# A change to a kernel

A Trainium2 kernel in Tile. Each change is traced through the code before it is run; then its result is given, and at the end why.

## The inputs

From the reference program:

~~~python
D_MODEL = 1024
BATCH = 1
SEQ = 512
DEPTH = 2
GRID_W = 64
CTX_LEN = 256
N_EVEN = (DEPTH + 1) // 2
N_ODD = DEPTH // 2
HEAD_DIM = 64
ATTN_HEADS = (D_MODEL // 2) // HEAD_DIM
ATTN_KV_HEADS = ATTN_HEADS // 4
ATTN_GROUP = ATTN_HEADS // ATTN_KV_HEADS
WINDOW = 128
ATTN_BLOCK = 128
ROPE_BASE = 10000.0
HGRN_EXPAND = 128
HGRN_WIDTH = D_MODEL // 2
HGRN_HEADS = HGRN_WIDTH // HGRN_EXPAND
HGRN_DK = HGRN_EXPAND
HGRN_DV = HGRN_EXPAND
CHUNK = 64
RET_HEADS = 4
RET_DK = D_MODEL // RET_HEADS
RET_DV = 2 * RET_DK
RET_BASE = 10000.0
FFN_HIDDEN = -(-8 * D_MODEL // (3 * 256)) * 256
A_Q = ATTN_HEADS * HEAD_DIM
A_KV = ATTN_KV_HEADS * HEAD_DIM
EVEN_PARTS = (('a_q', A_Q), ('a_k', A_KV), ('a_v', A_KV), ('b_q', HGRN_WIDTH), ('b_ff', HGRN_WIDTH),
              ('b_fb', HGRN_WIDTH), ('b_i', HGRN_WIDTH), ('b_g', HGRN_WIDTH))
EVEN_IN = A_Q + 2 * A_KV + 5 * HGRN_WIDTH
EVEN_OUT = A_Q + HGRN_HEADS * HGRN_DV
ODD_OUT = RET_HEADS * RET_DV
EPS = 1e-6
def setup_inputs(seed=0):
    out = dict(first_inputs(seed))
    for name, value in second_inputs(seed + 1).items():
        if name != "x":
            out[name + "_2"] = value
    return out
def setup_inputs(seed=0):
    import zlib
    import numpy as np
    out = dict(_drawn_inputs(seed))
    spreads = {}
    factors = {'norm_g': 3.002,
     'attn_qk_norm_g': 8.0,
     'attn_sink': 8.0,
     'hgrn_out_norm_g': 8.0,
     'hgrn_lb': 8.0,
     'conv_dw_b_2': 11.458,
     'conv_ln_b_2': 20.404,
     'diff_lambda_k2_2': 11.322,
     'post_mix_w_2': 4.056,
     'pre_mlp_w_2': 3.759,
     'post_mlp_w_2': 4.194,
     'conv_ln_w_2': 7.074,
     'diff_lambda_k1_2': 3.797,
     'diff_subln_w_2': 5.852,
     'delta_norm_w_2': 8.0}
    for name, (base, spread) in spreads.items():
        noise = np.random.default_rng([zlib.crc32(name.encode()), seed]).standard_normal(out[name].shape)
        drawn = base * np.exp(spread * noise) if base else spread * noise
        out[name] = jnp.asarray(drawn.astype(out[name].dtype))
    for name, factor in factors.items():
        out[name] = (out[name] * factor).astype(out[name].dtype)
    return out
~~~

## The kernel

This version passes the check below. Parts that the changes do not touch are left out, as marked.

~~~python
import math
from contextlib import ExitStack
import numpy as np
import concourse.bass as bass
import concourse.tile as tile
from concourse import mybir
F32 = mybir.dt.float32
F32R = mybir.dt.float32r
U32 = mybir.dt.uint32
I32 = mybir.dt.int32
AF = mybir.ActivationFunctionType
ALU = mybir.AluOpType
AX = mybir.AxisListType
PSUM = bass.MemoryType.PSUM
P = 128
D = 1024
KT = 8
SEQ = 512
CTX = 256
FFN = 2816
def shape_constants():
# ... lines 22 to 25 left out
    same = ch[:, None] == ch[None, :]
# ... lines 27 to 47 left out
    for v, w in enumerate((64, 32, 16)):
        blk = (i // w)[:, None] == (i // w)[None, :]
        if v < 2:
            hs, ht = (s % w) >= w // 2, (t % w) >= w // 2
# ... lines 52 to 57 left out
    tok = np.arange(SEQ)
# ... lines 59 to 86 left out
    dc[:, 0] = i[:, None] % 64 <= n64
    dc[:, 1] = i[:, None] % 64 >= n64
# ... lines 89 to 95 stand in the diff
    c["rrope"] = np.stack([np.cos(ang), np.sin(ang)], 1)
    lg = np.log(1.0 - 2.0 ** (-5.0 - np.arange(4)))
# ... lines 98 to 107 left out
class Kern:
    def __init__(self, tc, I, out, tap=None):
        self.tc, self.nc, self.I, self.out = tc, tc.nc, I, out
        self._tap = tap
        self.load = {"act": 0.0, "dve": 0.0, "pool": 0.0}
        self.np = 0
        self.pd = self.px = None
    def tap(self, name, ap):
        if self._tap is not None and name in self._tap:
# ... lines 117 to 121 left out
    def split(self, hi, lo, src, n, psum=False):
# ... lines 123 to 145 left out
    def sub(self, out, a, b, n, psum=False):
        self.tt(out, a, b, n, ALU.subtract, psum)
    def tt(self, out, a, b, n, op, psum=False):
        nc = self.nc
        e = self.pick(dve=70 + 1.04 * n) if psum else self.pick(dve=70 + 1.04 * n, pool=110 + 2.2 * n)
        (nc.vector if e == "dve" else nc.gpsimd).tensor_tensor(out=out, in0=a, in1=b, op=op)
# ... lines 152 to 169 left out
    def wsplit(self, src):
        _, a, b = src.shape
        hi = self.p_whl.tile([P, 1024], F32R, tag="wh", name="wh")
        lo = self.p_whl.tile([P, 1024], F32R, tag="wl", name="wl")
# ... lines 174 to 187 left out
    def dense_tok(self, w, cols, srcs, evac, kt=KT, banks=None):
        n = sum(c[1] for c in cols)
        kk = min(kt, 1024 // n)
        kr = min(kt, 2048 // n // kk * kk)
        subs = []
        for k0 in range(0, kt, kr):
            raw = self.wload(w, cols, k0 * P, min(kr, kt - k0))
            for a in range(0, raw.shape[1], kk):
                b = min(kk, raw.shape[1] - a)
                subs.append((k0 + a, b, self.wsplit(raw[:, a:a + b])))
        if banks:
            sh, sl, _ = srcs[0]
            pss = [b() for b in banks]
            for k0, b, (wh, wl) in subs:
                for t, ps in enumerate(pss):
                    for j in range(b):
                        k = k0 + j
                        self.mm3(ps[:, :n], sh[:, k, t * P:(t + 1) * P], sl[:, k, t * P:(t + 1) * P],
                                 wh[:, j], wl[:, j], k == 0, k == kt - 1)
            for t, ps in enumerate(pss):
                evac(t, ps[:, :n])
            return
        tt = 0
        for sh, sl, m in srcs:
            for t in range(m // P):
                ps = self.psum()
                for k0, b, (wh, wl) in subs:
                    for j in range(b):
                        k = k0 + j
                        self.mm3(ps[:, :n], sh[:, k, t * P:(t + 1) * P], sl[:, k, t * P:(t + 1) * P],
                                 wh[:, j], wl[:, j], k == 0, k == kt - 1)
                evac(tt, ps[:, :n])
                tt += 1
    def banks(self, es, dense, other=0):
        self.np += 1
        self.pd = es.enter_context(self.tc.tile_pool(name=f"pd{self.np}", bufs=dense, space=PSUM))
        self.px = es.enter_context(self.tc.tile_pool(name=f"px{self.np}", bufs=other, space=PSUM)) if other else None
    def psum(self, shape=None):
# ... lines 226 to 234 left out
        mm(ps, ah, bh, start=first, stop=False)
        mm(ps, ah, bl, start=False, stop=False)
        mm(ps, al, bh, start=False, stop=last)
# ... lines 238 to 253 left out
        ps = self.psx()
# ... lines 255 to 257 left out
        nc, I = self.nc, self.I
# ... lines 259 to 283 left out
        sg = pool.tile([P, 16], F32, tag="csg", name="csg")
# ... lines 285 to 299 left out
        ps = self.psum()
# ... lines 301 to 344 left out
        tt, ts = self.nc.vector.tensor_tensor, self.nc.vector.tensor_scalar
# ... lines 346 to 354 left out
    def rstd_bcast(self, pool, tiles, n, nfeat, eps, bufs=2, gtag=None, ps=None):
        nc = self.nc
        nt = n // P
        accs = []
        for i, xk in enumerate(tiles):
            if gtag:
                sq = pool.tile([P, n], F32, tag=gtag[0], name="sq", bufs=gtag[1])
            else:
                sq = pool.tile([P, n], F32, tag=f"sa{i}" if i < 2 else "sq", name="sq", bufs=1 if i < 2 else bufs)
            nc.scalar.activation(sq, xk, AF.Square)
            if i < 2:
                accs.append(sq)
            else:
                a = accs[i % 2]
                (nc.vector, nc.gpsimd)[i % 2].tensor_tensor(out=a, in0=a, in1=sq, op=ALU.add)
        alloc = ps or self.psx
        pss = alloc()
        bmm = self.bank()
        for t in range(nt):
            for i, a in enumerate(accs):
                bmm(pss[:, t:t + 1], a[:, t * P:(t + 1) * P], self.ones[:, 0:1],
                                 start=(i == 0), stop=(i == len(accs) - 1))
        v = pool.tile([P, nt], F32, tag="nv", name="nv", bufs=2)
        nc.vector.tensor_scalar(out=v, in0=pss[:, :nt], scalar1=1.0 / nfeat, scalar2=eps, op0=ALU.mult, op1=ALU.add)
        y = pool.tile([P, nt], F32, tag="ny", name="ny", bufs=2)
        self.newton_rsqrt(pool, y, v, [P, nt], "nt")
        dg = pool.tile([P, nt, P], F32, tag=gtag[0] if gtag else "ndg", name="ndg", bufs=gtag[1] if gtag else 1)
        ps = alloc()
        for t in range(nt):
            nc.vector.tensor_scalar(out=dg[:, t], in0=self.ident, scalar1=y[:, t:t + 1], scalar2=None, op0=ALU.mult)
            nc.tensor.matmul(ps[:, t * P:(t + 1) * P], self.ones, dg[:, t], start=True, stop=True)
        return ps[:, :n]
    def norm_mod(self, pool, x, n, gs, sh, hh, hl, eps=1e-6):
        nc = self.nc
        rs = self.rstd_bcast(pool, [x[:, k, :n] for k in range(KT)], n, D, eps)
# ... lines 390 to 401 left out
        nc, I = self.nc, self.I
# ... lines 403 to 430 left out
        nc, I = self.nc, self.I
        w = I["even_w_in"][0]
        st = {}
# ... lines 434 to 439 left out
            sg = pool.tile([P, 512], F32, tag="sg", name="sg", bufs=1)
# ... lines 441 to 556 left out
        nc, I = self.nc, self.I
# ... lines 558 to 574 left out
                t = pool.tile([P, 512], F32, tag="qkv", name="qkv", bufs=2)
# ... lines 576 to 582 left out
        qk = pool.tile([P, 6, 10, 64], F32, tag="qk", name="qk")
# ... lines 584 to 590 left out
        for tt in range(6):
# ... lines 592 to 605 left out
        for tt in (4, 5, 0, 1, 2, 3):
# ... lines 607 to 612 left out
                    b = pool.tile([P, 4, 64], F32, tag="rb", name="rb", bufs=2)[:, :nh]
# ... lines 614 to 642 left out
        Pt = pool.tile([P, 4, 640], F32, tag="P", name="P", bufs=1)
# ... lines 644 to 687 left out
        tk = slice(qt * P, qt * P + P)
# ... lines 689 to 697 left out
    def swiglu(self, l, pool, srcs, targets, chunk=4):
        nc, I = self.nc, self.I
# ... lines 700 to 702 left out
        off = [0, srcs[0][2]]
# ... lines 704 to 724 left out
        def second(j0, H):
            nt = min(chunk, ntile - j0)
            hs = [(H[0][:, :, off[i]:off[i] + s[2]], H[1][:, :, off[i]:off[i] + s[2]], s[2]) for i, s in enumerate(srcs)]
            self.out_proj(wo, P * j0, nt, hs, lambda ct, i, ps: self.add_gated(targets[i][0], targets[i][1], ct, ps, ps.shape[1]))
        H = first(0)
        for j0 in range(0, ntile, chunk):
            nxt = first(j0 + chunk) if j0 + chunk < ntile else None
            second(j0, H)
            H = nxt
# ... lines 734 to 795 left out
    def ret_out(self, h, pool, A, v, g):
# ... lines 797 to 799 left out
        ps = []
# ... lines 801 to 806 left out
        rs = self.rstd_bcast(pool, ps, 512, 512, 1e-6, gtag=("t", 5))
        oh = pool.tile([P, 4, 512], F32R, tag="Ah", name="oh")
        ol = pool.tile([P, 4, 512], F32R, tag="Al", name="ol")
        for d in range(4):
            gd = g[d // 2][:, d % 2]
# ... lines 812 to 816 left out
    def layer1(self):
        tc, nc, I, x, ctx = self.tc, self.nc, self.I, self.x, self.ctx
        with ExitStack() as st:
# ... lines 820 to 823 left out
            with tc.tile_pool(name="n2", bufs=1, side="right") as p_n:
# ... lines 825 to 832 left out
            qk = self.ret_qk(0, p, a, b)
            v = self.ret_v(0, p, a, b)
            gate = self.mpart(1, 0, 2)
            for h in range(4):
# ... lines 837 to 839 left out
                if h < 3:
                    v = self.ret_v(h + 1, p, a, b)
                    qk = self.ret_qk(h + 1, p, a, b)
# ... lines 843 to 845 left out
        with ExitStack() as st:
            self.banks(st, 8)
            p_h = st.enter_context(tc.tile_pool(name="h3", bufs=1, side="right"))
            hh = p_h.tile([P, KT, 512], F32R, tag="hh", name="hh")
            hl = p_h.tile([P, KT, 512], F32R, tag="hl", name="hl")
            p_f = st.enter_context(tc.tile_pool(name="ff1", bufs=1))
# ... lines 852 to 859 left out
    def gates(self, l, pool, hsrc):
        nc, I = self.nc, self.I
# ... lines 862 to 864 left out
        hh, hl, _ = hsrc
        ps = self.psum()
        for k in range(KT):
            self.mm3(ps[:24], wh[:, k], wl[:, k], hh[:, k], hl[:, k], k == 0, k == KT - 1)
        gf = pool.tile([P, 512], F32, tag="E", name="gf", bufs=4)[:24]
        nc.vector.tensor_copy(gf, ps[:24])
        pt = self.psx()
        for tt in range(4):
            nc.tensor.transpose(pt[:, 24 * tt:24 * tt + 24], gf[:, tt * P:(tt + 1) * P], self.ident[:24, :24])
        pt3 = pt[:, :96].rearrange("p (a b) -> p a b", a=4)
        T = lambda n: pool.tile([P, 4, 12], F32, tag=n, name=n)
        beta, a, e, u, g = T("beta"), T("ga"), T("ge_"), T("gu"), T("gg")
        nc.scalar.activation(beta, pt3[:, :, 0:12], AF.Sigmoid)
# ... lines 878 to 880 left out
        bc = lambda t: t.unsqueeze(1).to_broadcast([P, 4, 12])
# ... lines 882 to 901 left out
        gc, egc, etl, beg = T("gc"), T("egc"), T("etl"), T("beg")
        for d in range(2):
            sl = slice(6 * d, 6 * d + 6)
# ... lines 905 to 908 left out
        nc.vector.tensor_tensor(out=beg, in0=beta, in1=egc, op=ALU.mult)
        gl = pool.tile([P, 3, 2, 4, 2], F32, tag="gl", name="gl")
        pg = self.psx()
        for f in range(3):
            for d in range(2):
                gb = pool.tile([P, 4, P], F32, tag="E", name="gb", bufs=4)
                src = g[:, :, 6 * d + 2 * f:6 * d + 2 * f + 2].unsqueeze(3).to_broadcast([P, 4, 2, 64])
                self.tt(gb.rearrange("p t (h a) -> p t h a", h=2), src, self.ones4, 512, ALU.mult)
                for tt in range(4):
                    o = 16 * f + 8 * d + 2 * tt
                    mm(pg[:, o:o + 2], gb[:, tt], self.dm[:, 4, 0:2], start=True, stop=True)
        nc.scalar.activation(gl.rearrange("p f a b c -> p (f a b c)"), pg[:, :48], AF.Exp)
# ... lines 921 to 931 stand in the diff
                nc.vector.scalar_tensor_tensor(out=c[:, :511], in0=ps[:, 1:], scalar=w(2), in1=c[:, :511], op0=ALU.mult, op1=ALU.add)
                nc.scalar.activation(c, c, AF.Silu)
                self.load["dve"] += 1200
                self.load["act"] += 1000
                pt = self.psf([P, 4, P])
                for tt in range(4):
                    nc.tensor.transpose(pt[:, tt], c[:, tt * P:(tt + 1) * P], self.ident)
                self.evac(tok[z].rearrange("p a b c -> p a (b c)"), pt, 512)
            return g
        for z in range(3):
            self.dense_fm(self.I["w_in_2"][l], [(1664 + 384 * z + P * f, P)], [hsrc], ev(z))
        return tok
    def delta_prep(self, l, f, pool, tok, G):
        nc = self.nc
        mm = nc.tensor.matmul
        tq, tk, tv = tok
        ss = pool.tile([P, 2, 4, 2], F32, tag="dss", name="dss")
        for z in range(2):
            sq = pool.tile([P, 4, 2, 64], F32, tag="E", name="dsq", bufs=4)
            nc.scalar.activation(sq, tok[z], AF.Square)
            nc.vector.tensor_reduce(out=ss[:, z], in_=sq, axis=AX.X, op=ALU.add)
        nc.vector.tensor_scalar(out=ss, in0=ss, scalar1=1e-6, scalar2=None, op0=ALU.add)
        y = pool.tile([P, 2, 4, 2], F32, tag="dy", name="dy")
# ... lines 955 to 957 left out
        b64 = lambda t: t.rearrange("p a b -> p (a b)").unsqueeze(2).to_broadcast([P, 8, 64])
        kq = pool.tile([P, 4, 2, P], F32, tag="kq", name="kq", bufs=2)
        for z, t in ((0, tk), (1, tq)):
# ... lines 961 to 964 left out
            self.evac(kq[:, :, z], pt, 512)
        hs = lambda d: slice(6 * d + 2 * f, 6 * d + 2 * f + 2)
        gb = lambda n, d: G[n][:, :, hs(d)].unsqueeze(3).to_broadcast([P, 4, 2, 64])
        eye = self.dmc[:, 2].unsqueeze(1).unsqueeze(1).to_broadcast([P, 4, 2, 64])
        E = {}
        new = lambda n: pool.tile([P, 4, 2, 64], F32, tag="E", name=n, bufs=4)
        for d in range(2):
            gd = new("gd")
            self.tt(gd, gb("gc", d), eye, 512, ALU.mult)
            pr = self.psx([P, 4, 2, 64])
            mm(pr, self.dm[:, 5], gd, start=True, stop=True)
            nc.vector.tensor_tensor(out=gd, in0=pr, in1=gb("gc", d), op=ALU.subtract)
            e = new("e0") if d == 0 else gd
            nc.vector.tensor_scalar(out=e, in0=gd, scalar1=0.0, scalar2=None, op0=ALU.min)
            nc.scalar.activation(e, e, AF.Exp)
            self.mul(flat(e), flat(e), self.dmc[:, d].unsqueeze(1).to_broadcast([P, 8, 64]), 512)
            E["q", d] = e
            if d == 0:
                E["k", 0] = e
                nc.vector.tensor_scalar(out=gd, in0=gd, scalar1=0.0, scalar2=None, op0=ALU.max)
                nc.scalar.activation(gd, gd, AF.Exp, scale=-1.0)
                self.mul(gd, gd, gb("beta", 0), 512)
                E["l"] = gd
            else:
                eb = new("eb")
                self.tt(eb, gb("beta", 1), eye, 512, ALU.mult)
                pr = self.psx([P, 4, 2, 64])
# ... lines 992 to 1000 stand in the diff
            for tt in range(4):
                for c in range(2):
                    cr = slice(64 * c, 64 * c + 64)
                    mm(pk[cr, :, tt], kq[r, tt, 0, cr], kq[r, tt, :, cr], start=True, stop=True)
            ev = lambda o, z, e: nc.vector.tensor_tensor(out=o[:, h], in0=pk[:, z], in1=e[:, :, h], op=ALU.mult)
            ev(L1, 0, E["l"])
            ev(KK[1], 0, E["k", 1])
            ev(KK[0], 0, E["k", 0])
# ... lines 1009 to 1037 stand in the diff
            nc.vector.tensor_tensor(out=t, in0=g[:, j + 1:, j:j + 1].to_broadcast([64, n, m]),
                                    in1=X[:, j:j + 1, :m].to_broadcast([64, n, m]), op=ALU.mult)
            nc.vector.tensor_tensor(out=X[:, j + 1:, :m], in0=X[:, j + 1:, :m], in1=t, op=ALU.subtract)
        self.load["dve"] += 25000
        nc.scalar.copy(g, X.rearrange("p a b -> p b a"))
        xd = self.p_dram.tile([2, 64, 1024], F32, tag=f"xd{l}{f}", name="xd")
        nc.sync.dma_start(xd[0], X.rearrange("p a b -> p (a b)"))
        nc.sync.dma_start(xd[1], g.rearrange("p a b -> p (a b)"))
# ... lines 1046 to 1064 stand in the diff
                s0 = 64 * c + 32 * d
                c0 = 64 * c + 32 * (1 - d)
                s_, c_ = slice(s0, s0 + 32), slice(c0, c0 + 32)
                sf, cf = slice(32 * d, 32 * d + 32), slice(32 * (1 - d), 32 * (1 - d) + 32)
                pq = self.psx([P, 2, 4, 32])
                for h in range(2):
                    for tt in range(4):
                        mm(pq[c_, h, tt], KK[s_, h, tt, cf], T[s_, 4 * h + tt], start=True, stop=True)
                if d == 0:
                    nc.vector.tensor_tensor(out=Q[c_], in0=pq[c_], in1=G["beta"][c_, :, hs].rearrange("p t h -> p h t").unsqueeze(3)
                                            .to_broadcast([32, 2, 4, 32]), op=ALU.mult)
                else:
                    nc.vector.tensor_copy(Q[c_], pq[c_])
                pz = self.psx([P, 2, 4, 32])
                for h in range(2):
                    for tt in range(4):
                        mm(pz[s_, h, tt], Q[c_, h, tt], Z[c_, 4 * h + tt, cf], start=True, stop=True)
                nc.vector.tensor_scalar(out=Z[s_, :, cf], in0=pz[s_].rearrange("p h t a -> p (h t) a"), scalar1=-1.0,
                                        scalar2=None, op0=ALU.mult)
            U = pool.tile([P, 4, 2, 64], F32, tag=f"U{d}", name="U")
# ... lines 1085 to 1103 left out
    def delta_scan(self, l, f, pool, psa, st, G):
        nc = self.nc
        mm = nc.tensor.matmul
        OI = [pool.tile([P, 4, 2, 2, 64], F32, tag=f"OI{d}", name="OI") for d in range(2)]
        kq = st["kq"]
        f2 = lambda t: t.rearrange("p a b -> p (a b)")
        for n in range(8):
            pas, vns = [None, None], [None, None]
            for d in range(2):
# ... lines 1113 to 1115 left out
                U, kd, Aq, wT = st["U"][d], st["kd"][d], st["Aq"][d], st["wT"][d]
# ... lines 1117 to 1131 left out
                if n < 7:
                    for h in range(2):
                        hr = slice(64 * h, 64 * h + 64)
                        pk = pa[hr, 128 + 64 * h:192 + 64 * h]
# ... lines 1136 to 1147 left out
    def delta_out(self, l, f, pool, OI, zd, cat, G):
        nc = self.nc
        z = pool.tile([P, 4, 2, 64], F32, tag="o2", name="zt", bufs=3)
        nc.sync.dma_start(z.rearrange("p t a b -> p t (a b)"), zd[:, :, 128 * f:128 * f + 128])
        q = [OI[d][:, :, 0] for d in range(2)]
        for d in range(2):
            b = G["egc"][:, :, 6 * d + 2 * f:6 * d + 2 * f + 2].unsqueeze(3).to_broadcast([P, 4, 2, 64])
            self.tt(q[d], q[d], b, 512, ALU.mult)
            self.tt(q[d], q[d], OI[d][:, :, 1], 512, ALU.add)
        o = pool.tile([P, 4, 2, 64], F32, tag="o2", name="oo", bufs=3)
        self.tt(o, q[0], q[1], 512, ALU.add)
        self.head_norm(pool, o, self.dnw[:, l], 1e-6, 1.0, ("o2", 3))
        self.mul(o, o, z, 512)
        self.to_feature(pool, o, cat, ("o2", 3), self.psx)
    def head_norm(self, pool, o, wrow, eps, mult, tag):
        nc = self.nc
        sq = pool.tile([P, 4, 2, 64], F32, tag=tag[0], name="hsq", bufs=tag[1])
# ... lines 1165 to 1167 left out
        nc.scalar.activation(sq, o, AF.Square)
        nc.vector.tensor_reduce(out=ss, in_=f(sq), axis=AX.X, op=ALU.add)
# ... lines 1170 to 1173 left out
        self.mul(f(o), f(o), y.unsqueeze(2).to_broadcast([P, 8, 64]), 512)
        self.mul(f(o), f(o), wrow.unsqueeze(1).to_broadcast([P, 8, 64]), 512)
    def to_feature(self, pool, o, dst, tag, ps):
        pt = ps([P, 4, P])
        for tt in range(4):
# ... lines 1179 to 1182 left out
    def conv_proj(self, l, pool, hsrc, hd):
        nc = self.nc
# ... lines 1185 to 1191 stand in the diff
                nc.vector.tensor_tensor(out=keep[0], in0=ps, in1=keep[0], op=ALU.mult)
                nc.sync.dma_start(hd[:, keep["z"]], keep[0])
# ... lines 1194 to 1196 left out
    def conv_taps(self, l, pool, hd):
        nc = self.nc
        hp = pool.tile([P, 2, 544], F32, tag="hp", name="hp")
        nc.gpsimd.memset(hp[:, :, 0:15], 0.0)
        nc.gpsimd.memset(hp[:, :, 527:544], 0.0)
        nc.sync.dma_start(hp[:, :, 15:527], hd)
        acc = pool.tile([P, 2, 512], F32, tag="cacc", name="cacc")
        for z in range(2):
            w = lambda t: self.dw[:, l, t, z:z + 1]
            a = acc[:, z]
            bias = self.vec("conv_dw_b_2", 2 * l + z, 1)
            nc.scalar.activation(a, hp[:, z, 0:512], AF.Identity, bias=bias, scale=w(0))
            for t in range(1, 31):
                v = hp[:, z, t:t + 512]
                if z == 0:
                    nc.vector.scalar_tensor_tensor(out=a, in0=v, scalar=w(t), in1=a, op0=ALU.mult, op1=ALU.add)
                else:
                    m = pool.tile([P, 512], F32, tag="cm", name="cm", bufs=2)
                    nc.scalar.activation(m, v, AF.Copy, scale=w(t))
                    nc.gpsimd.tensor_tensor(out=a, in0=a, in1=m, op=ALU.add)
        self.load["act"] += 31 * 480
        self.load["dve"] += 31 * 600
        self.load["pool"] += 31 * 1200
        return acc
    def conv_norm(self, l, pool, acc, cat):
        nc = self.nc
        pm = self.psum()
        bmm = self.bank()
        for t in range(4):
            for z in range(2):
                bmm(pm[:, t:t + 1], acc[:, z, t * P:(t + 1) * P], self.ones[:, 0:1], start=z == 0, stop=z == 1)
        mu = pool.tile([P, 4], F32, tag="cmu", name="cmu")
        nc.vector.tensor_scalar(out=mu, in0=pm[:, :4], scalar1=1.0 / 256, scalar2=None, op0=ALU.mult)
        dg = pool.tile([P, 4, P], F32, tag="cm", name="cdg", bufs=2)
        pb = self.psum()
        for t in range(4):
            nc.vector.tensor_scalar(out=dg[:, t], in0=self.ident, scalar1=mu[:, t:t + 1], scalar2=None, op0=ALU.mult)
            nc.tensor.matmul(pb[:, t * P:(t + 1) * P], self.ones, dg[:, t], start=True, stop=True)
        for z in range(2):
            nc.vector.tensor_tensor(out=acc[:, z], in0=acc[:, z], in1=pb, op=ALU.subtract)
        rs = self.rstd_bcast(pool, [acc[:, 0], acc[:, 1]], 512, 256, 1e-5, gtag=("cm", 2), ps=self.psum)
        for z in range(2):
            a = acc[:, z]
            nc.vector.scalar_tensor_tensor(out=a, in0=a, scalar=self.vec("conv_ln_w_2", 2 * l + z, 1), in1=rs, op0=ALU.mult, op1=ALU.mult)
            nc.scalar.activation(a, a, AF.Silu, bias=self.vec("conv_ln_b_2", 2 * l + z, 1))
            nc.sync.dma_start(cat[:, z], a)
    def diff_proj(self, l, pool, hsrc, qk):
        nc = self.nc
# ... lines 1245 to 1252 stand in the diff
                    self.load["act"] += 480
                    self.load["dve"] += 662
                    for g in range(4):
                        x = lo if (g % 2, g // 2)[z] else hi
                        nc.sync.dma_start(qk[f][z, g], x)
                self.dense_fm(self.I["w_in_2"][l], [(c0 + P * f, P)], [hsrc], ev)
# ... lines 1259 to 1270 stand in the diff
                for z in range(2):
                    r = 64 * h + 32 * m
                    nc.sync.dma_start(t[:, 512 * z:512 * z + 512].bitcast(F32), qk[f][z, :, r:r + 32])
                s["qk"].append(t)
            if h == 0:
                s["dv"] = pool.tile([P, 4, 2, 64], F32, tag="dv", name="dv", bufs=2)
                nc.sync.dma_start(s["dv"].rearrange("p t a b -> p t (a b)"), vd[:, :, 128 * f:128 * f + 128])
                s["o"] = pool.tile([P, 4, 2, 64], F32, tag="do", name="do", bufs=2)
            else:
                s["dv"], s["o"] = heads[hd - 1]["dv"], heads[hd - 1]["o"]
            s["sm"] = pool.tile([P, 4, 2], F32, tag="dsm", name="dsm", bufs=2)
            s["rs"] = pool.tile([P, 4, 2], F32, tag="drs", name="drs", bufs=2)
            s["mx"] = pool.tile([P, 4, 2], F32, tag="dmx", name="dmx", bufs=2)
        def scores(b):
            hd, qb = b // 4, b % 4
            if qb == 0:
                head(hd)
            s = heads[hd]
            if b % 2 == 0:
                blocks[b // 2] = (self.p_raw.tile([P, 2048], F32, tag="raw", name="dP").rearrange("p (q m c) -> p q m c", q=2, m=2),
                                  self.p_whl.tile([P, 1024], F32R, tag="wl", name="dat").bitcast(F32).rearrange("p (q k c) -> p q k c", q=2, k=4))
            pe = blocks[b // 2][0][:, b % 2]
# ... lines 1293 to 1298 left out
                nc.vector.tensor_tensor_reduce(out=pe[:, m], in0=ps, in1=s["bias"][:, o0:o0 + 512], scale=1.0, scalar=3.0e38,
                                               op0=ALU.add, op1=ALU.min, accum_out=mx)
# ... lines 1301 to 1303 left out
        def outputs(b):
            hd, qb = b // 4, b % 4
# ... lines 1306 to 1308 left out
            sm, rs = s["sm"][:, qb], s["rs"][:, qb]
# ... lines 1310 to 1322 left out
            if qb == 3:
                o = s["o"]
                nc.vector.tensor_tensor(out=o[:, :, h], in0=s["po"], in1=s["rs"][:, :, 0:1].to_broadcast([P, 4, 64]), op=ALU.mult)
                if h == 1:
                    f = hd // 2
                    self.head_norm(pool, o, self.dsw[:, l], 1e-5, 1.0 - (0.8 - 0.6 * math.exp(-0.3 * l)), ("do", 2))
                    self.to_feature(pool, o, cat[:, 2 + f], ("do", 2), self.psum)
# ... lines 1330 to 1336 left out
    def second_consts(self, pool, tmp):
        nc, I = self.nc, self.I
        r = lambda ap: ap.rearrange("l a (r p) -> (l a r) p", p=P)
        T = lambda n, s: pool.tile(s, F32, tag=n, name=n)
        self.dm = T("dm", [P, 6, P])
# ... lines 1342 to 1349 stand in the diff
            t = T(n, [P, rows])
            nc.vector.tensor_copy(t, v)
            setattr(self, n, t.rearrange("p (l t c) -> p l t c", l=2, t=3 if n == "cw" else 31))
        self.dnw = T("dnw", [P, 2, 64])
# ... lines 1354 to 1361 stand in the diff
        pr = tmp.tile([P, 2, 2, 32], F32, tag="lamp", name="lamp")
# ... lines 1363 to 1365 left out
        nc.vector.tensor_reduce(out=sm, in_=pr, axis=AX.X, op=ALU.add)
        nc.scalar.activation(sm, sm, AF.Exp)
        self.nlam = T("nlam", [P, 2])
# ... lines 1369 to 1374 left out
    def post_add(self, pool, y, w):
        nc, x = self.nc, self.x
        rs = self.rstd_bcast(pool, [y[:, k] for k in range(KT)], SEQ, D, 1e-6)
        for k in range(KT):
            nc.vector.scalar_tensor_tensor(out=y[:, k], in0=y[:, k], scalar=w[:, k:k + 1], in1=rs, op0=ALU.mult, op1=ALU.mult)
            self.tt(x[:, k], x[:, k], y[:, k], 512, ALU.add)
    def second(self, l):
        tc, nc, I = self.tc, self.nc, self.I
# ... lines 1383 to 1385 left out
        zd = pd.tile([P, 4, 384], F32, tag=f"zd{l}", name="zd")
        vd = pd.tile([P, 4, 384], F32, tag=f"vd{l}", name="vd")
        hd = pd.tile([P, 2, 512], F32, tag=f"hd{l}", name="hd")
        qk = [pd.tile([2, 4, P, 512], F32, tag=f"qk{l}{f}", name="qk") for f in range(3)]
        cat = pd.tile([P, KT, 512], F32, tag=f"cat{l}", name="cat")
# ... lines 1391 to 1393 left out
        cv = p_cv.enter_context(tc.tile_pool(name=f"cv{l}", bufs=1, side="right"))
        p_hs = ExitStack()
        p_h = p_hs.enter_context(tc.tile_pool(name=f"h4{l}", bufs=1, side="right"))
        hh = p_h.tile([P, KT, 512], F32R, tag="hh", name="hh")
        hl = p_h.tile([P, KT, 512], F32R, tag="hl", name="hl")
        with tc.tile_pool(name=f"n4{l}", bufs=1, side="right") as p_n:
            self.norm_plain(p_n, self.x, self.vec("pre_mix_w_2", KT * l, KT), hh, hl)
        nc.sync.dma_start(xs, self.x)
        self.p_x.close()
        if l == 0:
            p_2 = self.es.enter_context(tc.tile_pool(name="c2", bufs=1))
            with tc.tile_pool(name="c2t", bufs=1) as tmp:
                self.second_consts(p_2, tmp)
        psa = p_ps.enter_context(tc.tile_pool(name=f"sA{l}", bufs=2, space=PSUM))
        self.pf = p_ps.enter_context(tc.tile_pool(name=f"fx{l}", bufs=2, space=PSUM))
        hs = (hh, hl, 512)
# ... lines 1410 to 1412 left out
        for s in self.S:
            for t in s:
# ... lines 1415 to 1421 stand in the diff
                    nc.scalar.activation(t, ps, act)
                nc.sync.dma_start(dst[:, tt], t)
# ... lines 1424 to 1451 stand in the diff
        p_dl.close()
        p_ps.close()
        with ExitStack() as st:
            E = st.enter_context
# ... lines 1456 to 1458 left out
            self.banks(st, 8)
            y = E(tc.tile_pool(name=f"y{l}", bufs=1, side="right")).tile([P, KT, 512], F32, tag="y", name="y")
# ... lines 1461 to 1468 left out
            with tc.tile_pool(name=f"cc{l}", bufs=1) as pc:
                for r0, c0, kt in ((640, 5, 3), (0, 0, 2), (256, 2, 3)):
                    ch = pc.tile([P, 3, 512], F32R, tag="ch", name="ch", bufs=3)
                    cl = pc.tile([P, 3, 512], F32R, tag="cl", name="cl", bufs=3)
# ... lines 1473 to 1477 left out
            with tc.tile_pool(name=f"n5{l}", bufs=1, side="right") as p_n:
# ... lines 1479 to 1488 left out
    def mlp(self, l, pool, hs, y, chunk=4):
        nc, I = self.nc, self.I
# ... lines 1491 to 1511 left out
        H = first(0)
        for j0 in range(0, 32, chunk):
            nxt = first(j0 + chunk) if j0 + chunk < 32 else None
            second(j0, H)
            H = nxt
    def run(self, upto=99):
        tc, nc, I = self.tc, self.nc, self.I
        with ExitStack() as es:
            E = es.enter_context
            self.es = es
            self.p_dram = E(tc.tile_pool(name="scratch", bufs=1, space=bass.MemoryType.DRAM))
            self.p_const = E(tc.tile_pool(name="const", bufs=1))
            self.p_raw = E(tc.tile_pool(name="raw", bufs=2))
            self.p_whl = E(tc.tile_pool(name="whl", bufs=4))
# ... lines 1526 to 1534 left out
            with tc.tile_pool(name="outp", bufs=2) as po, ExitStack() as st:
# ... lines 1536 to 1538 left out
    def layer0(self, es, upto):
        tc, nc, I = self.tc, self.nc, self.I
        xd = self.p_dram.tile([P, KT, 768], F32, tag="xd", name="xd")
        ps_a = ExitStack()
        self.banks(ps_a, 3, 3)
        self.po = ps_a.enter_context(tc.tile_pool(name="po", bufs=2, space=PSUM))
# ... lines 1545 to 1553 left out
        with tc.tile_pool(name="st", bufs=1) as p_s:
# ... lines 1555 to 1563 left out
        with tc.tile_pool(name="gla", bufs=1) as p_g:
            self.gla_consts(p_g)
            self.tap("hh", hh.bitcast(F32))
            for h in range(4):
                st = self.gla_proj(h, p_g, hsrc)
# ... lines 1569 to 1588 left out
        with tc.tile_pool(name="att", bufs=1, side="right") as p_a, tc.tile_pool(name="sc", bufs=2, space=PSUM) as p_sc:
            self.attn_consts(p_a)
            qkv = self.attn_load(p_a, qd)
# ... lines 1592 to 1623 left out
def body(tc, I, out, tap=None, upto=99):
# ... lines 1625 to 1632 left out
def kernel(**inputs):
# ... lines 1634 to 1636 left out
    arrays, I = {}, {}
    given = {name: np.ascontiguousarray(inputs[name]) for name in _INS}
    for name, a in [*given.items(), *(("k_" + k, v) for k, v in shape_constants().items())]:
# ... lines 1640 to 1646 stand in the diff
~~~

## The check

Each version is built for the chip and then run in the instruction-level simulator with its race detector on. The run must end, and the outputs must be finite and agree with the reference within bounds. A version can fail by a data race, a semaphore race, a deadlock, NaN or inf, wrong values, a read of memory that it has not written, or a refusal by the build. The simulator fills memory that was never written with NaN and refuses most reads of bytes that still belong to an earlier tile. Tile gives a tile its slot at its first write; tiles of one tag take their slots in the order in which the code first writes them, while other ready work may be reordered; a deadlock over slots is found when the kernel is built.

## Change 1, to the kernel above

~~~diff
--- before.py
+++ after.py
@@ -89,7 +89,7 @@
     dc[:, 2] = i[:, None] % 64 == n64
     c["dmc"] = dc.reshape(P, 192)
     c["eye32"] = np.tile(np.eye(32).reshape(1, 1024), (64, 1))
-    c["fm"] = np.stack([-(i // 32 % 2), -(i // 64)], 1)
+    c["half"] = np.stack([i % 64 < 32, i % 64 >= 32], 1)
     c["dist"] = -np.abs(np.arange(896)[None, :] - 384 - i[:, None])
     theta = 1.0 / (10000.0 ** np.linspace(0.0, 1.0, 128))
     ang = theta[:, None] * tok[None, :]
@@ -921,11 +921,11 @@
         return dict(beta=beta, gc=gc, egc=egc, etl=etl, beg=beg, gl=gl)
     def delta_proj(self, l, f, pool, hsrc):
         nc = self.nc
-        tok = [pool.tile([P, 4, 2, 64], F32, tag="tok" + n, name="tok" + n) for n in "qkv"]
+        tok = [pool.tile([P, 4, 2, 64], F32, tag="tok" + n, name="tok" + n, bufs=1 if n == "q" else 2) for n in "qkv"]
         cw = self.cw[:, l]
         def ev(z):
             def g(j, i, ps):
-                c = pool.tile([P, 512], F32, tag="pc", name="pc", bufs=4)
+                c = pool.tile([P, 512], F32, tag="pc", name="pc", bufs=3)
                 w = lambda tap: cw[:, tap, 3 * z + f:3 * z + f + 1]
                 nc.scalar.activation(c, ps, AF.Copy, scale=w(1))
                 nc.vector.scalar_tensor_tensor(out=c[:, 1:], in0=ps[:, :511], scalar=w(0), in1=c[:, 1:], op0=ALU.mult, op1=ALU.add)
@@ -992,9 +992,9 @@
                 mm(pr, self.dm[:, 5], eb, start=True, stop=True)
                 nc.vector.tensor_tensor(out=eb, in0=pr, in1=e, op=ALU.mult)
                 E["k", 1] = eb
-        KK = [pool.tile([P, 2, 4, 64], F32, tag=f"KK{d}", name="KK") for d in range(2)]
-        Aq = [pool.tile([P, 2, 4, 64], F32, tag=f"Aq{d}", name="Aq") for d in range(2)]
-        L1 = pool.tile([P, 2, 4, 64], F32, tag="L1", name="L1")
+        KK = [pool.tile([P, 2, 4, 64], F32, tag=f"KK{d}", name="KK", bufs=2) for d in range(2)]
+        Aq = [pool.tile([P, 2, 4, 64], F32, tag=f"Aq{d}", name="Aq", bufs=2) for d in range(2)]
+        L1 = pool.tile([P, 2, 4, 64], F32, tag="E", name="L1", bufs=4)
         for h in range(2):
             r = slice(64 * h, 64 * h + 64)
             pk = self.psx([P, 2, 4, 64])
@@ -1009,29 +1009,26 @@
             ev(Aq[0], 1, E["q", 0])
             ev(Aq[1], 1, E["q", 1])
         self.load["dve"] += 3400 + 1800
-        gd_ = self.p_dram.tile([P, 2, 512], F32, tag=f"gd{l}{f}", name="gdd")
+        gd_ = self.p_dram.tile([64 * 2080 + 2048], F32, tag=f"gd{l}{f}", name="gdd")
         for d, t in ((0, L1), (1, KK[1])):
-            nc.sync.dma_start(gd_[:, d], t.rearrange("p a b c -> p (a b c)"))
-        VB, kd = [], []
+            for c in range(2):
+                nc.sync.dma_start(self.dview(gd_, (4 * d + 2 * c) * 2080, [[64, 64], [8 * 2080, 8], [1, 64]]),
+                                  t[64 * c:64 * c + 64].rearrange("p a b c -> p (a b) c"))
+        kd = []
         for d in range(2):
-            v = pool.tile([P, 4, 2, 2, 64], F32, tag=f"VB{d}", name="VB")
-            self.tt(v[:, :, :, 0], tv, gb("beta", d), 512, ALU.mult)
-            self.tt(v[:, :, :, 1], tk, gb("beg", d), 512, ALU.mult)
-            k = pool.tile([P, 4, 2, 64], F32, tag=f"kd{d}", name="kd")
+            k = pool.tile([P, 4, 2, 64], F32, tag=f"kd{d}", name="kd", bufs=2)
             self.tt(k, tk, gb("etl", d), 512, ALU.mult)
-            VB.append(v)
             kd.append(k)
-        return dict(VB=VB, kd=kd, kq=kq, KK=KK, Aq=Aq, gd=gd_)
+        return dict(kd=kd, kq=kq, KK=KK, Aq=Aq, gd=gd_, tk=tk, tv=tv)
+    def dview(self, t, off, dims):
+        return bass.AP(tensor=t.tensor, offset=t.offset + off, ap=dims)
     def delta_solve(self, l, f, pool, st):
         nc = self.nc
         g = pool.tile([64, 32, 32], F32, tag="chG", name="chG")
         X = pool.tile([64, 32, 32], F32, tag="chX", name="chX")
         tmp = pool.tile([64, 256], F32, tag="chT", name="chT")
-        lanes = lambda d, c, b: slice(32 * d + 16 * c + 8 * b, 32 * d + 16 * c + 8 * b + 8)
-        blocks = [(d, c, b, 64 * c + 32 * b) for d in range(2) for c in range(2) for b in range(2)]
-        for d, c, b, o in blocks:
-            nc.sync.dma_start(g[lanes(d, c, b)], st["gd"][o:o + 32, d].rearrange("i (n j) -> n i j", n=8)[:, :, 32 * b:32 * b + 32])
-        nc.sync.dma_start(X.rearrange("p a b -> p (a b)"), self.I["k_eye32"])
+        nc.sync.dma_start(g, self.dview(st["gd"], 0, [[2080, 64], [64, 32], [1, 32]]))
+        nc.scalar.dma_start(X.rearrange("p a b -> p (a b)"), self.I["k_eye32"])
         for j in range(31):
             n, m = 31 - j, j + 1
             t = tmp[:, :n * m].rearrange("p (a b) -> p a b", a=n)
@@ -1046,19 +1043,26 @@
         Z = [pool.tile([P, 8, 64], F32, tag=f"Z{d}", name="Z") for d in range(2)]
         T = [pool.tile([P, 8, 32], F32, tag=f"Tb{d}", name="Tb") for d in range(2)]
         for d in range(2):
-            nc.gpsimd.memset(Z[d], 0.0)
-        for d, c, b, o in blocks:
-            v = lambda x: xd[x, lanes(d, c, b)].rearrange("n (i j) -> i n j", i=32)
-            nc.sync.dma_start(Z[d][o:o + 32, :, 32 * b:32 * b + 32], v(1 - d))
-            if b == d:
-                nc.sync.dma_start(T[d][o:o + 32], v(d))
+            v = lambda x: self.dview(xd, x * 65536 + 4096 * d, [[32, P], [8192, 8], [1, 32]])
+            Zc = pool.tile([P, 8, 32], F32, tag="Q", name="Zc", bufs=2)
+            nc.sync.dma_start(Zc, v(1 - d))
+            nc.sync.dma_start(T[d], v(d))
+            self.tt(Z[d].rearrange("p n (b j) -> p n b j", b=2), Zc.unsqueeze(2).to_broadcast([P, 8, 2, 32]),
+                    self.half.unsqueeze(1).unsqueeze(3).to_broadcast([P, 8, 2, 32]), 512, ALU.mult)
         st["Z"], st["T"] = Z, T
     def delta_uw(self, l, f, pool, st, G):
         nc = self.nc
         mm = nc.tensor.matmul
         st["U"], st["wT"] = [], []
+        VBs = []
         for d in range(2):
-            Z, T, KK, VB = st["Z"][d], st["T"][d], st["KK"][d], st["VB"][d]
+            v = pool.tile([P, 4, 2, 2, 64], F32, tag=f"VB{d}", name="VB")
+            gb = lambda n: G[n][:, :, 6 * d + 2 * f:6 * d + 2 * f + 2].unsqueeze(3).to_broadcast([P, 4, 2, 64])
+            self.tt(v[:, :, :, 0], st["tv"], gb("beta"), 512, ALU.mult)
+            self.tt(v[:, :, :, 1], st["tk"], gb("beg"), 512, ALU.mult)
+            VBs.append(v)
+        for d in range(2):
+            Z, T, KK, VB = st["Z"][d], st["T"][d], st["KK"][d], VBs[d]
             hs = slice(6 * d + 2 * f, 6 * d + 2 * f + 2)
             Q = pool.tile([P, 2, 4, 32], F32, tag="Q", name="Q", bufs=2)
             for c in range(2):
@@ -1185,7 +1189,7 @@
         keep = {}
         def ev(j, i, ps):
             if j % 2 == 0:
-                sg = pool.tile([P, 512], F32, tag="pc", name="csg", bufs=4)
+                sg = pool.tile([P, 512], F32, tag="pc", name="csg", bufs=3)
                 nc.scalar.activation(sg, ps, AF.Sigmoid)
                 keep[0] = sg
             else:
@@ -1245,8 +1249,8 @@
         for f in range(3):
             for z, scale, c0 in ((0, -float(np.float32(32 ** -0.5)), 512), (1, 1.0, 896)):
                 def ev(j, i, ps, f=f, z=z, scale=scale):
-                    hi = pool.tile([P, 512], F32, tag="pc", name="dhi", bufs=4)
-                    lo = pool.tile([P, 512], F32, tag="pc", name="dlo", bufs=4)
+                    hi = pool.tile([P, 512], F32, tag="pc", name="dhi", bufs=3)
+                    lo = pool.tile([P, 512], F32, tag="pc", name="dlo", bufs=3)
                     nc.scalar.activation(hi.bitcast(F32R), ps, AF.Copy, scale=scale)
                     nc.vector.scalar_tensor_tensor(out=lo.bitcast(F32R), in0=ps, scalar=scale, in1=hi,
                                                    op0=ALU.mult, op1=ALU.subtract)
@@ -1259,12 +1263,14 @@
     def diff(self, l, pool, qk, vd, cat, between):
         nc = self.nc
         heads, blocks = {}, {}
+        dist = pool.tile([P, 896], F32, tag="dist", name="dist")
+        nc.scalar.dma_start(dist, self.I["k_dist"])
         def head(hd):
             f, h = hd // 2, hd % 2
             slope = [2.0 ** -2, 2.0 ** -4, 2.0 ** -6, 2.0 ** -8, 2.0 ** -1, 2.0 ** -3][hd]
             s = heads[hd] = {}
             s["bias"] = pool.tile([P, 896], F32, tag="abias", name="abias", bufs=2)
-            nc.gpsimd.tensor_scalar(out=s["bias"], in0=self.dist, scalar1=-slope, scalar2=0.0, op0=ALU.mult, op1=ALU.add)
+            nc.gpsimd.tensor_scalar(out=s["bias"], in0=dist, scalar1=-slope, scalar2=0.0, op0=ALU.mult, op1=ALU.add)
             s["qk"] = []
             for m in range(2):
                 t = self.p_whl.tile([P, 1024], F32R, tag="wh", name="dqk")
@@ -1342,8 +1348,8 @@
         nc.scalar.dma_start(self.dm, I["k_dm"].rearrange("p (a b) -> p a b", a=6))
         self.dmc = T("dmc", [P, 3, 64])
         nc.scalar.dma_start(self.dmc, I["k_dmc"].rearrange("p (a b) -> p a b", a=3))
-        self.fm = T("fm", [P, 2])
-        nc.scalar.dma_start(self.fm, I["k_fm"])
+        self.half = T("half", [P, 2])
+        nc.scalar.dma_start(self.half, I["k_half"])
         self.ones4 = self.ones.unsqueeze(1).to_broadcast([P, 4, P]).rearrange("p t (h a) -> p t h a", h=2)
         for n, src, rows in (("cw", "delta_conv_w_2", 54), ("dw", "conv_dw_w_2", 124)):
             v = self.vec_rows(tmp, [r(I[src])], n + "r")
@@ -1354,8 +1360,6 @@
         nc.scalar.dma_start(self.dnw, I["delta_norm_w_2"].partition_broadcast(P))
         self.dsw = T("dsw", [P, 2, 64])
         nc.scalar.dma_start(self.dsw, I["diff_subln_w_2"].partition_broadcast(P))
-        self.dist = T("dist", [P, 896])
-        nc.scalar.dma_start(self.dist, I["k_dist"])
         lam = tmp.tile([P, 4, 2, 32], F32, tag="lam", name="lam")
         for i, n in enumerate(("q1", "k1", "q2", "k2")):
             nc.scalar.dma_start(lam[:, i], I[f"diff_lambda_{n}_2"].partition_broadcast(P))
@@ -1415,7 +1419,7 @@
                 nc.gpsimd.memset(t, 0.0)
         def park(dst, act=None):
             def ev(tt, ps):
-                t = pool.tile([P, 384], F32, tag="pc", name="pk", bufs=4)
+                t = pool.tile([P, 384], F32, tag="pc", name="pk", bufs=3)
                 if act is None:
                     self.evac(t, ps, 384)
                 else:
@@ -1424,28 +1428,37 @@
             return ev
         banks = [self.psum, self.psum, self.psf, self.psf]
         G = self.gates(l, pool, hs)
-        sd, tok = {}, {}
+        sd, tok, OI = {}, {}, {}
+        def prep(f):
+            sd[f] = self.delta_prep(l, f, pool, tok[f], G)
+            self.delta_solve(l, f, pool, sd[f])
+        def scan(f):
+            OI[f] = self.delta_scan(l, f, pool, psa, sd[f], G)
+        def out(f):
+            self.delta_out(l, f, rb, OI[f], zd, cat[:, 5 + f], G)
         tok[0] = self.delta_proj(l, 0, pool, hs)
+        prep(0)
+        tok[1] = self.delta_proj(l, 1, pool, hs)
+        prep(1)
         self.conv_proj(l, pool, hs, hd)
-        sd[0] = self.delta_prep(l, 0, pool, tok[0], G)
-        self.delta_solve(l, 0, pool, sd[0])
-        tok[1] = self.delta_proj(l, 1, pool, hs)
+        self.delta_uw(l, 0, pool, sd[0], G)
+        scan(0)
+        tok[2] = self.delta_proj(l, 2, pool, hs)
+        acc = self.conv_taps(l, cv, hd)
+        self.delta_uw(l, 1, pool, sd[1], G)
+        prep(2)
         self.dense_tok(w, [(2816, 384)], [hs], park(zd, AF.Silu), banks=banks)
-        for f in range(3):
-            self.delta_uw(l, f, pool, sd[f], G)
-            OI = self.delta_scan(l, f, pool, psa, sd[f], G)
-            if f < 2:
-                sd[f + 1] = self.delta_prep(l, f + 1, pool, tok[f + 1], G)
-                self.delta_solve(l, f + 1, pool, sd[f + 1])
-            self.delta_out(l, f, pool, OI, zd, cat[:, 5 + f], G)
-            if f == 0:
-                tok[2] = self.delta_proj(l, 2, pool, hs)
-                acc = self.conv_taps(l, cv, hd)
-                self.dense_tok(w, [(1280, 384)], [hs], park(vd), banks=banks)
-                self.diff_proj(l, pool, hs, qk)
-                p_hs.close()
+        self.dense_tok(w, [(1280, 384)], [hs], park(vd), banks=banks)
+        self.diff_proj(l, pool, hs, qk)
+        p_hs.close()
         p_rb = ExitStack()
         rb = p_rb.enter_context(tc.tile_pool(name=f"rb{l}", bufs=1, side="right"))
+        out(0)
+        scan(1)
+        out(1)
+        self.delta_uw(l, 2, pool, sd[2], G)
+        scan(2)
+        out(2)
         self.diff(l, rb, qk, vd, cat, lambda f: self.conv_norm(l, cv, acc, cat) if f == 0 else None)
         p_rb.close()
         p_cv.close()
@@ -1640,7 +1653,7 @@
         arrays[f"in_{name}_dram"] = a
         I[name] = nc.dram_tensor(f"in_{name}_dram", a.shape, mybir.dt.from_np(a.dtype), kind="ExternalInput").ap()
     out = nc.dram_tensor("out_0_dram", (1, SEQ, D), F32, kind="ExternalOutput").ap()
-    with tile.TileContext(nc) as tc:
+    with tile.TileContext(nc, schedule_with_timeline_sim=True) as tc:
         body(tc, I, out[0])
     r = run_bass_kernel_spmd(nc, [arrays], core_ids=[0])
     return r.results[0]["out_0_dram"]
~~~

### Trace

1. Hunks in order.
- Constants: `fm` leaves, `half` [128,2] arrives.
- `delta_proj`: tags `tokk`, `tokv` get 2 slots, `tokq` stays at 1; tag `pc` goes from 4 to 3, also in `conv_proj`, `diff_proj` and `park`.
- `delta_prep`: `KK{d}`, `Aq{d}`, `kd{d}` get 2 slots; `L1` moves into tag `E` (4 slots); `VB` leaves; the DRAM tile `gd` becomes flat, 64*2080+2048 floats, written through `dview`.
- `delta_solve`: one load of `g`, one of `X`; `Z[d]` is built by a multiply from a new tile `Zc` in tag `Q` (2 slots); `T[d]` takes one DMA.
- `delta_uw`: `VB{d}` is built here from `st["tv"]`, `st["tk"]`.
- `diff`: `dist` is loaded locally; `second_consts` drops `fm` and `dist`, adds `half`.
- `second`: the calls are reordered; `prep(1)` now precedes `delta_uw(l, 0, ...)`; `delta_out` uses pool `rb`.
- `kernel`: `schedule_with_timeline_sim=True`.

2. `half`. `self.half = T("half", [P, 2])` is filled from `I["k_half"]` in `second_consts`, which runs at l == 0 before any `prep`. The key `c["half"]` becomes `k_half`. The old `fm` was an integer array and the new one is boolean; the conversion to float is in left-out lines. Columns are 1 for i % 64 < 32 and for i % 64 >= 32. No printed line still reads `self.fm` or `self.dist`.

3. Does the flat `gd` layout match? A write for (d, c) puts row i, matrix n, column j at (4d+2c)*2080 + 64i + 16640n + j. A read takes lane p, row i, column j at 2080p + 64i + j. With p = 8n+4d+2c+b, the extra 2080b equals 32 rows of 64 plus 32 columns, the diagonal block b. First lane: 0. Middle lane 27 (n=3, d=0, c=1, b=1): 56160 = 49920 + 4160 + 2080, correct. Last element: 63*2080 + 31*64 + 31 = 133055, also the last one written, below 135168. Matrices occupy 4096 of every 4160 floats, so none overlap and no gap is read.

4. Does the `xd` read match the new lane order? Offset 32q + 8192n + j + 4096d, with q = 64c+32b+i, is 1024*(8n+4d+2c+b) + 32i + j. That is lane p's row i. `Z` becomes `Zc` in column block b and zero in the other, as the old memset plus block DMAs gave. `T` now has rows of both b, but the printed matmul reads only `T[s_, ...]` with s0 = 64c+32d, the b == d rows. Values close. The multiply has three free dimensions per operand, all in SBUF, so VectorE or GpSimd may run it.

5. `L1` in tag `E`. Live before it: `gd` of d=0 (as `E["l"]`), `e0`, `gd` of d=1, `eb`: four of four. Each is still read at h=1. Does `L1`, first written at h=0, block for ever? The `KK` and `Aq` evacuations do not read `L1`. If `ev(KK[1], 0, E["k", 1])` could go ahead at h=0 and h=1 while `L1` waits, it would free `eb`. That needs two `px` buffers; the `banks` call is left out. So this place is possible trouble, not shown to be a cycle.

6. Slots of `tok`, `KK`, `Aq`, `kd`, `kq` over three f. The third tile of each comes in `delta_proj(l, 2)` or `prep(2)`. The f=0 readers of `tk`, `tv`, `KK` are in `delta_uw(l, 0)`, and those of `Aq`, `kd`, `kq` end in `scan(0)`, both earlier. These close. `tokq` with one slot is last read in `delta_prep`, before the next projection. `pc` at 3 holds the `hi`, `lo` pair of `diff_proj` with one spare, so it closes.

7. Slots of `Z`. The line `Z = [pool.tile([P, 8, 64], F32, tag=f"Z{d}", name="Z") for d in range(2)]` gives no `bufs`, and `Tb{d}` likewise. The pool's default is in left-out lines; the same hunk set writes `bufs=2` onto `KK`, `Aq` and `kd`, which had none, so a default of 1 is the reading that fits. Formerly `delta_prep`/`delta_solve` of f+1 came after `delta_uw` of f. Now the order is `prep(0)`, `prep(1)`, then `delta_uw(l, 0)`. So `Z0` of f=1 needs its first write while `Z0` of f=0 still has readers ahead: `Z[c_, 4 * h + tt, cf]` in `delta_uw(l, 0)`.

8. Can reordering rescue that, as it may rescue `L1`? `delta_uw(l, 0)` does not read any f=1 tile, so it could run before the f=1 `Z` multiply. It does need tag `Q`, though: `Q = pool.tile([P, 2, 4, 32], F32, tag="Q", name="Q", bufs=2)`. The first writes in tag `Q`, in code order:
- tiles 1, 2: `Zc` of f=0, d=0 and 1; both released after their multiplies into the free `Z0`, `Z1`.
- tiles 3, 4: `Zc` of f=1, d=0 and 1; filled by DMA from `xd`, taking both slots.
- tiles 5, 6: `Q` of `delta_uw(l, 0)`.
Tile 5 cannot precede tiles 3 and 4, since tiles of a tag are first written in code order. It needs one of them released.

9. What releases tile 3? Its only reader is `self.tt(Z[d]..., Zc.unsqueeze(2)..., ...)` for f=1, d=0, which first-writes `Z0` of f=1. That needs the slot of `Z0` of f=0. Its release waits for `mm(pz[s_, h, tt], Q[c_, h, tt], Z[c_, 4 * h + tt, cf], ...)` in `delta_uw(l, 0)`, which reads tile 5. Tile 4 is held in the same way through `Z1`, also read only in that call, whose d=1 part uses tile 6. The chain is tile 5 → tile 3 or 4 → `Z` of f=1 → `Z` of f=0 released → `delta_uw(l, 0)` → tile 5. No choice of ready work breaks it.

10. `VB` is written and read inside `delta_uw`. `U` and `wT` of f=1 follow `scan(0)`, those of f=2 follow `scan(1)`. `OI` of f=1 is first written after `out(0)`. `prep(2)` follows `delta_uw(l, 1)`, so the `Z` of f=2 has no such cycle. `dist` in `diff` is loaded before `head` reads it. `dview` keeps the tile's `tensor` and `offset`; whether the builder accepts a one-dimensional DRAM tile is not shown.

11. Weighing. The cycle of step 9 arises on every schedule if `Z{d}` has one slot, and is met when slots are assigned at build time. The `L1` case of step 5 would be the same kind of fault, if it bites. The index arithmetic is sound, so wrong values are unlikely. The remaining doubts are the pool's unseen default and a builder refusal of the flat DRAM tile. The forecast is a deadlock over the `Q` and `Z` slots, found when the kernel is built.

Verdict before the run: it deadlocks (chance of passing: 7 in 100).

### Result

The version deadlocked.

~~~text
DeadlockException: Deadlock detected!
Tile chX_18152 (needed by I-18155, InstDMACopy from kernel.py::1031) is waiting for a slot of tag 'chX' (without tag= or offset=, a tile's tag is its name) of pool 'dl0' (bufs=1); all of that tag's slots are held by chX_17834.
Tile OI_19816 (needed by I-19819, InstMemset from kernel.py::1131) is waiting for a slot of tag 'OI0' of pool 'dl0' (bufs=1); all of that tag's slots are held by OI_18514.
Tile OI_19817 (needed by I-19827, InstMemset from kernel.py::1131) is waiting for a slot of tag 'OI1' of pool 'dl0' (bufs=1); all of that tag's slots are held by OI_18515.
Tile L1_17795 (needed by I-17805, InstTensorTensor from kernel.py::1005) is waiting for a slot of tag 'E' of pool 'dl0' (bufs=4); all of that tag's slots are held by e0_17771, eb_17786, gd_17766, gd_17778.
Tile VB_18936 (needed by I-18937, InstTensorTensor from kernel.py::151) is waiting for a slot of tag 'VB0' of pool 'dl0' (bufs=1); all of that tag's slots are held by VB_18364.
Tile VB_18939 (needed by I-18940, InstTensorTensor from kernel.py::151) is waiting for a slot of tag 'VB1' of pool 'dl0' (bufs=1); all of that tag's slots are held by VB_18367.
Tile tokq_18680 (needed by I-18724, InstTensorCopy from kernel.py::157) is waiting for a slot of tag 'tokq' (without tag= or offset=, a tile's tag is its name) of pool 'dl0' (bufs=1); all of that tag's slots are held by tokq_17916.
Tile drs_20886 (needed by I-20951, InstReciprocal from kernel.py::1316) is waiting for a slot of tag 'drs' (without tag= or offset=, a tile's tag is its name) of pool 'rb0' (bufs=2); all of that tag's slots are held by drs_20581, drs_20782.
If the tiles on a line above must be live at the same time, raise bufs= for their tag or give some of them another tag.
  line 1656, in kernel: with tile.TileContext(nc, schedule_with_timeline_sim=True) as tc:
~~~

## Trying a fix

Step 5 left `L1` open; the message settles it. `L1_17795` waits for tag `E`, whose four slots hold `gd_17766`, `e0_17771`, `gd_17778` and `eb_17786`. All four are read again at h = 1, after `L1`'s first write at h = 0. The change's line that moved `L1` into `E` set this off. A slot free at that point is needed. Tag `pc` has the same tile size, and no printed `pc` tile is live across `delta_prep`, so it costs no space.

Pool `dl0` has `bufs=1`, so the cycle of steps 7 to 9 is also real. Building `Z` and `T` at the start of `delta_uw` puts each `Zc` behind the previous readers of `Z`, again without more slots, and keeps `prep(1)` early.

~~~diff
--- before.py
+++ after.py
@@ -995,5 +995,5 @@
         KK = [pool.tile([P, 2, 4, 64], F32, tag=f"KK{d}", name="KK", bufs=2) for d in range(2)]
         Aq = [pool.tile([P, 2, 4, 64], F32, tag=f"Aq{d}", name="Aq", bufs=2) for d in range(2)]
-        L1 = pool.tile([P, 2, 4, 64], F32, tag="E", name="L1", bufs=4)
+        L1 = pool.tile([P, 2, 4, 64], F32, tag="pc", name="L1", bufs=3)
         for h in range(2):
             r = slice(64 * h, 64 * h + 64)
@@ -1041,4 +1041,7 @@
         nc.sync.dma_start(xd[0], X.rearrange("p a b -> p (a b)"))
         nc.sync.dma_start(xd[1], g.rearrange("p a b -> p (a b)"))
+        st["xd"] = xd
+    def delta_inv(self, pool, st):
+        nc, xd = self.nc, st["xd"]
         Z = [pool.tile([P, 8, 64], F32, tag=f"Z{d}", name="Z") for d in range(2)]
         T = [pool.tile([P, 8, 32], F32, tag=f"Tb{d}", name="Tb") for d in range(2)]
@@ -1054,4 +1057,5 @@
         nc = self.nc
         mm = nc.tensor.matmul
+        self.delta_inv(pool, st)
         st["U"], st["wT"] = [], []
         VBs = []
~~~

In code order each first write now finds a slot whose earlier tile has had its last use: `L1` in `pc`, `Zc` and `Q` in tag `Q`, and `Z`, `T`, `VB` within one `delta_uw`. `KK`, `Aq`, `kd`, `tokk` and `tokv` close with two slots. No slot is added. What remains is the SBUF total, which the change itself raised, the new flat DRAM views, and whether left-out lines hold a `pc` tile or convert `half` to float. A pass is the likelier outcome. Chance of passing: 76 in 100.

The patched version passed the check.

The run confirms the two moves together; neither was run alone, and the patched version was not run on a chip. The patch cures the fault. It gives up loading `Z` and `T` inside `prep(f)`, and `L1` now shares three `pc` slots with the projections. A fifth `E` slot at every `E` line should mend the first fault too, if SBUF has the room. The forecast's "each first write" covers left-out lines, so it is partly a guess.

## Why change 1 failed

The message's own rule decides: tiles live at the same time need as many slots as there are tiles. Before the change `L1` had a tag of its own, so its first write did not depend on the readers of the `E` tiles. Step 5's way out was that `ev(KK[1], 0, E["k", 1])` at h = 1 frees `eb` first. The message shows `eb` still held, so that way out did not open.

The second rule is the trace's: a tile first written ahead of the last use of the tile before it in a one-slot tag must not hold back what that last use needs. Before the change, `delta_prep` and `delta_solve` of f+1 came after `delta_uw` of f, and `Z` took no slot of tag `Q`.

On a chip. The build stops while the instructions are being ordered, so no program exists and nothing reaches a chip.

The trace in hindsight. The forecast was right, but the trace rested it on a cause the message does not name: `Q` and `Z` appear nowhere in it. Step 5 found the reported place, with the right count of four of four, and left it as "possible trouble, not shown to be a cycle"; the message shows it blocks. Step 11 put it second ("if it bites"); it belongs first, as `prep(0)` comes before the f=1 `Z`. Step 7's guess at the pool's default is supported by the message, which prints `dl0` with bufs=1. The cycle of steps 8 and 9 holds in the printed code, was not run by itself, and is absent from the patched version. Step 10's doubt about the flat DRAM tile is settled: the patched version keeps it and passed.

To carry over. When a tile is moved into a shared tag, count the tiles of that tag still to be read at its first write, and give the tag one slot more than that count, or the tile another tag, unless a printed line proves an earlier release. When a producer is moved ahead of an earlier consumer, check that while it waits for a one-slot tag it holds no slot that the consumer needs.
